# A change to a kernel

A Trainium2 kernel in Tile. Each change is traced through the code before it is run; then its result is given, and at the end why.

## The inputs

From the reference program:

~~~python
D_MODEL = 1024
BATCH = 1
SEQ = 2048
DEPTH = 1
DEC_BATCH = 8
DEC_SEQ = 1
PAST_LEN = 16384
PAGE_SIZE = 128
EPS = 1e-6
D_LRU = D_MODEL
LRU_BLOCKS = 8
LRU_BW = D_LRU // LRU_BLOCKS
LRU_C = 8.0
CONV_W = 4
GLA_HEADS = 4
GLA_DV = D_MODEL // GLA_HEADS
GLA_DK = GLA_DV // 2
GLA_RANK = 16
GLA_TAU = 16.0
GLA_CHUNK = 64
D_GLA = GLA_HEADS * GLA_DV
D_MIX = D_LRU + D_GLA
IN_SIZES = (D_LRU, D_LRU, GLA_HEADS * GLA_DK, GLA_HEADS * GLA_DK, D_GLA, GLA_RANK, D_GLA)
D_IN = sum(IN_SIZES)
SPLITS = [int(s) for s in np.cumsum(IN_SIZES)[:-1]]
kernel_name = "hymba_rglru_gla_adaln_step"
_drawn_inputs = setup_inputs
def setup_inputs(seed: int = 0) -> dict:
    key = jax.random.key(seed)
    ks = jax.random.split(key, 24)
    nrm = lambda k, s, sc: jax.random.normal(k, s, jnp.float32) * sc
    u = jax.random.uniform(ks[14], (DEPTH, D_LRU), jnp.float32, 0.9, 0.999)
    s = u ** (1.0 / LRU_C)
    lru_lambda = jnp.log(s) - jnp.log1p(-s)
    return {
        "x_prompt": nrm(ks[0], (BATCH, SEQ, D_MODEL), 1.0),
        "x_sample": nrm(ks[1], (DEC_BATCH, DEC_SEQ, D_MODEL), 1.0),
        "state_lru_h": nrm(ks[2], (DEPTH, DEC_BATCH, D_LRU), 0.5),
        "state_lru_conv": nrm(ks[3], (DEPTH, DEC_BATCH, CONV_W - 1, D_LRU), 1.0),
        "state_gla": nrm(ks[4], (DEPTH, DEC_BATCH, GLA_HEADS, GLA_DK, GLA_DV), 1.0),
        "c_prompt": nrm(ks[5], (BATCH, D_MODEL), 1.0),
        "c_sample": nrm(ks[6], (DEC_BATCH, D_MODEL), 1.0),
        "g_norm": 1.0 + nrm(ks[7], (DEPTH, D_MODEL), 0.02),
        "w_ada": nrm(ks[8], (DEPTH, D_MODEL, 3 * D_MODEL), 0.5 * D_MODEL ** -0.5),
        "b_ada": nrm(ks[9], (DEPTH, 3 * D_MODEL), 0.02),
        "w_in": nrm(ks[10], (DEPTH, D_MODEL, D_IN), D_MODEL ** -0.5),
        "conv_w": nrm(ks[11], (DEPTH, CONV_W, D_LRU), CONV_W ** -0.5),
        "conv_b": nrm(ks[12], (DEPTH, D_LRU), 0.02),
        "w_gate_x": nrm(ks[13], (DEPTH, LRU_BLOCKS, LRU_BW, LRU_BW), LRU_BW ** -0.5),
        "b_gate_x": nrm(ks[15], (DEPTH, D_LRU), 0.02),
        "w_gate_a": nrm(ks[16], (DEPTH, LRU_BLOCKS, LRU_BW, LRU_BW), LRU_BW ** -0.5),
        "b_gate_a": nrm(ks[17], (DEPTH, D_LRU), 0.02),
        "lru_lambda": lru_lambda,
        "w_gla_g2": nrm(ks[18], (DEPTH, GLA_RANK, GLA_HEADS * GLA_DK), GLA_RANK ** -0.5),
        "b_gla_g2": nrm(ks[19], (DEPTH, GLA_HEADS * GLA_DK), 0.02),
        "g_gla_norm": 1.0 + nrm(ks[20], (DEPTH, GLA_HEADS, GLA_DV), 0.02),
        "w_out": nrm(ks[21], (DEPTH, D_MIX, D_MODEL), D_MIX ** -0.5),
        "g_final": 1.0 + nrm(ks[22], (D_MODEL,), 0.02),
    }
def setup_inputs(seed=0):
    import zlib
    import numpy as np
    out = dict(_drawn_inputs(seed))
    spreads = {}
    factors = {'b_gate_x': 8.0, 'b_gate_a': 8.0, 'b_gla_g2': 5.926, 'g_gla_norm': 8.0, 'g_final': 2.796}
    for name, (base, spread) in spreads.items():
        noise = np.random.default_rng([zlib.crc32(name.encode()), seed]).standard_normal(out[name].shape)
        drawn = base * np.exp(spread * noise) if base else spread * noise
        out[name] = __import__('jax').numpy.asarray(drawn.astype(out[name].dtype))
    for name, factor in factors.items():
        out[name] = (out[name] * factor).astype(out[name].dtype)
    return out
~~~

## The kernel

This version passes the check below. Parts that the changes do not touch are left out, as marked.

~~~python
import heapq
from contextlib import ExitStack, contextmanager
import concourse.bass as bass
import concourse.tile as tile
from concourse import mybir
from concourse._compat import with_exitstack
F32 = mybir.dt.float32
F32R = mybir.dt.float32r
I32 = mybir.dt.int32
AF = mybir.ActivationFunctionType
OP = mybir.AluOpType
P = 128
D = 1024
KT = D // P
T = 2048
TH = T // 2
NS = 8
H = 4
DK = 128
# ... lines 20 to 28 left out
SEGS = ((0, 512), (512, 512))
HEADS = (3, 0, 1, 2)
# ... lines 31 to 36 left out
SLOTS = ({A11: 0, A12: 1, A21: 2, A22: 3, S1: 4, S2: 5, S3: 6, S4: 2},
# ... lines 38 to 41 left out
def hybrid_kernel(ctx, tc, i, o):
    nc = tc.nc
    V, S, G, PE, SP = nc.vector, nc.scalar, nc.gpsimd, nc.tensor, nc.sync
    const = ctx.enter_context(tc.tile_pool(name="const", bufs=1))
    dpool = ctx.enter_context(tc.tile_pool(name="dpool", bufs=1, space=bass.MemoryType.DRAM))
    psum = ctx.enter_context(tc.tile_pool(name="psum", bufs=1, space=bass.MemoryType.PSUM))
    def acc():
        return psum.tile([P, 512], F32, tag="acc", name="acc", bufs=4)
    def tps():
        return psum.tile([P, 512], F32, tag="tp", name="tp", bufs=2)
# ... lines 52 to 57 left out
    od = [dpool.tile([8, P, TH], F32, tag=f"od{n}", name="od") for n in range(2)]
# ... lines 59 to 64 left out
    cp = p1.enter_context(tc.tile_pool(name="cp", bufs=1))
    hnp = p1.enter_context(tc.tile_pool(name="hnp", bufs=1))
    ops = p1.enter_context(tc.tile_pool(name="ops", bufs=1))
    wpx = ExitStack()
    wp = xp = None
    def open_wp():
        nonlocal wp, xp
        wp = wpx.enter_context(tc.tile_pool(name="wp", bufs=2, reuse_waits="tile"))
        for _ in range(3):
            wp.tile([P, 2, 1088], F32R, tag="w", name="place", bufs=3)
        for _ in range(2):
            wp.tile([P, 1088], F32, tag="wr", name="place")
        xp = wpx.enter_context(tc.tile_pool(name="xp", bufs=2, reuse_waits="tile"))
        for _ in range(2):
            xp.tile([P, TH + NS], F32, tag="xt", name="place")
# ... lines 80 to 82 left out
    V.tensor_scalar(ident, jp, 0.0, None, op0=OP.is_equal)
    stT = const.tile([P, KT, 20], F32, name="stT")
# ... lines 85 to 97 left out
    aml = cp.tile([P, 4, P], F32R, tag="aml", name="aml")
    vecT = cp.tile([P, KT, NROW], F32, name="vecT")
    sc = cp.tile([P, KT, 32], F32, tag="sc", name="sc")
# ... lines 101 to 106 left out
    lc2 = cp.tile([P, KT], F32, name="lc2")
    lc4 = cp.tile([P, KT], F32, name="lc4")
# ... lines 109 to 111 left out
    hc = cp.tile([P, KT], F32, name="hc")
    g2s = cp.tile([P, H * DK], F32R, tag="g2s", name="g2s")
    S.copy(g2s, am)
# ... lines 115 to 118 left out
        before = {id(x) for x in traced}
# ... lines 120 to 127 left out
    def rsqrt(pool, out, ss, n, rows, scale):
# ... lines 129 to 131 left out
        V.tensor_scalar(x, ss, scale, EPS, op0=OP.mult, op1=OP.add)
        V.tensor_scalar(t.bitcast(I32), x.bitcast(I32), 1, None, op0=OP.logical_shift_right)
# ... lines 134 to 138 left out
    gls = hnp.tile([P, TH + NS], F32R, tag="gls", name="gls")
    for c in (0, 512, TH + NS - 512):
        S.copy(gls[:, c:c + 512], am)
    hnp.tile([P, PAD], F32, name="pad")
    place = {}
    def new_op(half, op):
        place[op] = ops.tile([P, 2, 4, 512], F32R, tag=f"o{SLOTS[half][op]}", name=f"op{op}")
        return place[op]
    for op in (A11, A12, A21, A22):
        new_op(0, op)
    def part(u, k, c):
        k0, n = (k, 0) if isinstance(k, int) else (k.start, k.stop - k.start)
        t = place[BLOCK[c.start // 512, k0 // 4]]
        c0 = c.start % 512
        return t[:, u, k0 % 4 if n == 0 else slice(k0 % 4, k0 % 4 + n), c0:c0 + c.stop - c.start]
    class Scratch:
# ... lines 155 to 158 left out
        def tile(self, shape, dtype, tag=None, name=None, bufs=1):
            key = tag or name
            n = 1
            for m in shape[1:]:
                n *= m
            size = n // 2 if dtype == mybir.dt.bfloat16 else n
            if key not in self.tags:
                own = []
                for _ in range(bufs):
                    k = next(k for k, u in enumerate(self.used) if u + size <= 4096)
                    own.append((k, self.used[k]))
                    self.used[k] += (size + 7) // 8 * 8
                self.tags[key] = [own, 0, size]
            e = self.tags[key]
            assert size <= e[2], (key, size, e)
            k, a = e[0][e[1] % len(e[0])]
            e[1] += 1
            t = self.places[k][:shape[0], a:a + size]
            if dtype != F32R:
                t = t.bitcast(dtype)
            if len(shape) > 2:
                names = "abcdef"[:len(shape) - 1]
                t = t.rearrange(f"p ({' '.join(names)}) -> p {' '.join(names)}", **dict(zip(names, shape[1:])))
            return t
# ... lines 183 to 200 left out
    def turn(xt, k):
# ... lines 202 to 206 left out
    def apply(pt, t0, k, m, low=True):
# ... lines 208 to 210 left out
        for j, kt in enumerate(k):
            S.activation(f[:, j * w:(j + 1) * w], pt[:, j * w:(j + 1) * w], AF.Identity,
                         scale=Gm[:, kt, 8:9], bias=Sh[:, kt, 8:9])
# ... lines 214 to 221 left out
    def apply_first(pt, k, split):
        split(1)
        f = xp.tile([P, 512], F32, tag="f512", name="hnf").rearrange("p (k t) -> p k t", t=256)
        for j, kt in enumerate(k):
            y = pt[:, j * 256:(j + 1) * 256]
            S.activation(part(0, kt, slice(0, 256)), y, AF.Identity, scale=Gm[:, kt, 8:9], bias=Sh[:, kt, 8:9])
# ... lines 228 to 230 left out
        split(1)
# ... lines 232 to 240 left out
    def sample_cols(raw, n, dst, tmp, bank, units=1):
# ... lines 242 to 245 left out
        S.copy(tmp[:, :n], ps[:, :n])
        def turn():
# ... lines 248 to 250 left out
            for a, (d, scale) in enumerate(dst):
                V.tensor_scalar(d, po[:, a * NS:(a + 1) * NS], scale, None, op0=OP.mult)
        after(units, turn)
    parts = {}
    stores, splits, loads = [], [], []
    def weights(col, n, k0=0, nk=KT, samples=False, both=None, later=False, pieces=1):
# ... lines 257 to 263 left out
        if not known:
            raw = wp.tile([P, 1088], F32, tag="wr", name="wr")[:, :nk * n].rearrange("p (k n) -> p k n", n=n)
            for k in range(0, nk, nk // pieces):
# ... lines 267 to 269 left out
                loads.append(load) if k else load()
        split = []
        for k in range(0, nk, nk // pieces):
            r = slice(k, k + nk // pieces)
            split += [lambda r=r: S.copy(hi[:, r], raw[:, r]),
# ... lines 275 to 279 left out
        else:
            splits.extend(split)
            if not later:
                split_parts()
            parts[col, k0] = dpool.tile([P, 2, nk * n], F32, tag=f"w{col}_{k0}", name="parts")
            stores.append((parts[col, k0], both[:, :, c].bitcast(F32)))
# ... lines 286 to 294 left out
    def take(col, n, k0, nk, raw):
# ... lines 296 to 301 left out
        else:
            with behind(S), behind(V):
                S.copy(hi, raw)
                V.tensor_tensor(lo, raw, hi.bitcast(F32), op=OP.subtract)
            parts[col, k0] = dpool.tile([P, 2, nk * n], F32, tag=f"w{col}_{k0}", name="parts")
            after(0.5, lambda: G.dma_start(parts[col, k0], both[:, :, c].bitcast(F32)))
        return [hi, lo, raw]
    def split_parts(n=2):
        for _ in range(n):
# ... lines 311 to 317 left out
    def value_mm(ps, c, w, n, kts):
        for kt in range(*kts):
            hi, lo, _ = w[kt // 4]
# ... lines 321 to 323 left out
    def project_part(ps, w, kts):
        hi, lo, _ = w
# ... lines 326 to 363 left out
    def constants():
# ... lines 365 to 370 left out
        S.activation(la, la, AF.Exp, scale=-1.0)
        S.activation(la, la, AF.Ln, bias=1.0)
        V.tensor_scalar(lb, vecT[:, :, R_LAM], 0.0, None, op0=OP.min)
        V.tensor_tensor(la, lb, la, op=OP.subtract)
        V.tensor_scalar(lc2, la, 4.0, None, op0=OP.mult)
        V.tensor_scalar(lc4, la, -2.0, None, op0=OP.mult)
# ... lines 377 to 384 left out
        V.tensor_tensor(g2r, g2r, g2h.bitcast(F32), op=OP.subtract)
# ... lines 386 to 389 left out
    def open_rt():
        nonlocal rtp
        rtp = rtx.enter_context(tc.tile_pool(name="rt", bufs=1, side="right"))
    open_rt()
    with tc.tile_pool(name="ada", bufs=1, side="right") as ap:
        wa = []
        def load_ada(c, kts=(0, 4)):
            for kt in kts:
                for n in range(2):
# ... lines 399 to 401 left out
                    wa.append(w)
# ... lines 403 to 419 left out
        wv0.append(weights(V0 + HEADS[0] * DV, DV + RANK, 4, 4, later=True))
        load_ada(3)
        xt45 = [xp.tile([P, TH + NS], F32, tag="xt", name="xt")[:, :D] for t in range(2)]
        for t in range(2):
            SP.dma_start(xt45[t], i["x_prompt"][0, (4 + t) * P:(5 + t) * P])
        wkq0.append(weights(Q0 + HEADS[0] * DK, DK, both=rtp.tile([P, 2, D], F32R, tag="rt", name="wq"), later=True))
# ... lines 426 to 435 left out
        pa = psum.tile([P, 4, P], F32, tag="kv", name="pa", bufs=1)
# ... lines 437 to 457 left out
        with in_order():
# ... lines 459 to 464 left out
            S.activation(s9, pc, AF.Tanh, scale=0.5)
# ... lines 466 to 471 left out
            pt = turn(xt0[0:2], (0, 1))
# ... lines 473 to 479 left out
            lower = apply(turn(xt0[2:4], (0, 1)), 2, (0, 1), 2, False)
            ada(1, (4, KT))
            for c in range(1, 4):
# ... lines 483 to 485 left out
                pt = [turn(xt0, (kt,)) for kt in k]
# ... lines 487 to 498 left out
    def first_head():
# ... lines 500 to 502 left out
        def evict(tt, ps, low=None):
            hi, lo = vh[tt // 4][:, tt % 4], vl[tt // 4][:, tt % 4]
            S.copy(hi, ps[:, :DV])
# ... lines 506 to 510 left out
            else:
                low.append(lower)
            return turn48
        def second(g, u, low=True):
            x = xt0[4 + 2 * g:6 + 2 * g]
            return apply(turn(x, (2 * u, 2 * u + 1)), 4 + 2 * g, (2 * u, 2 * u + 1), 2, low)
# ... lines 517 to 522 left out
        with in_order():
# ... lines 524 to 530 left out
            for tt in range(4):
                value_mm(begun[tt][:, :n], slice(tt * P, (tt + 1) * P), wv0, n, (6, KT))
                ranks.append(evict(tt, begun[tt], low))
# ... lines 534 to 539 left out
            vectors(4, NROW, psum.tile([P, 512], F32, tag="kv", name="pv", bufs=1))
# ... lines 541 to 544 left out
            def middle():
                second(0, 2)
                second(0, 3)
                d1.append(gla_decay(0, h, 0, True))
# ... lines 549 to 572 left out
    def project(w, c0, n, mid=None):
        hi, lo, _ = w
# ... lines 575 to 577 left out
            PE.matmul(ps[:, :n], hi[:, kt], a, start=kt == 0, stop=False)
            PE.matmul(ps[:, :n], hi[:, kt], b, start=False, stop=False)
            PE.matmul(ps[:, :n], lo[:, kt], a, start=False, stop=kt == KT - 1)
            if kt == 3:
                (mid or (lambda: tick(0.5)))()
        return ps[:, :n]
    def spill(y, ct, half, c0, q=S):
        t0 = (half * TH + c0) // P
        q.dma_start(mixd[t0:t0 + 4, :, ct].rearrange("t p c -> p t c"), y.rearrange("p (t c) -> p t c", c=P))
    def late_spill(z, ct, half, c0):
        def go():
            with behind(S):
                spill(z, ct, half, c0)
# ... lines 591 to 597 stand in the diff
    clock = [0, 0]
    def after(units, fn, gla=False):
        clock[1] += 1
        heapq.heappush(pend, (clock[0] + units, clock[1], fn, gla))
    def tick(units=1.0):
        clock[0] += units
        while pend and pend[0][0] <= clock[0]:
            heapq.heappop(pend)[2]()
    def flush():
        while pend:
            heapq.heappop(pend)[2]()
    def flush_gla():
        while any(e[3] for e in pend):
# ... lines 611 to 614 left out
    def ada_gate(room, then):
        pg = acc()
        def step(kt):
# ... lines 618 to 620 left out
            def mm():
# ... lines 622 to 627 left out
                else:
                    gr = room.tile([P, D], F32, tag="x0")[:, :256]
                    S.copy(gr, pg[:, :256])
# ... lines 631 to 634 left out
    def low_dma(out, src):
        with behind(SP):
            SP.dma_start(out, src)
    def out_weights(f, hp, pp, own_g, then):
        def begin(q):
            g = own_g()
            bt = pp.tile([P, 2, 256], F32, tag="p", name="bt", bufs=2)
            with behind(SP):
# ... lines 643 to 645 left out
            def add():
                with behind(V):
# ... lines 648 to 650 left out
        def load(q, m):
            r = hp.tile([P, 2, 2, 256], F32, tag="r", name="r", bufs=2)
            with behind(SP):
# ... lines 654 to 657 left out
        def step(q, m, r, g):
# ... lines 659 to 663 left out
            with behind(V):
                for a in range(2):
                    V.tensor_tensor(r[:, a], r[:, a], g, op=OP.mult)
            def combine():
                with behind(V):
# ... lines 669 to 673 left out
            def high():
                ps = [pp.tile([P, 2, 256], F32R, tag="p", name="p", bufs=2) for _ in parts]
                with behind(S):
                    for p, (n, x) in zip(ps, parts):
                        S.copy(p[:, 0], x)
                if m < 3:
                    ahead.append(load(q, m + 1))
                after(0.5, lambda: lower(ps))
            def lower(ps):
                with behind(V):
# ... lines 684 to 699 left out
    def low_rank(src, r, t0, pool=None):
# ... lines 701 to 706 left out
        def turn48():
            if t0 == TH:
                pt = tps()
            elif q == 0:
# ... lines 711 to 714 left out
            if q == 3 or t0 == TH:
# ... lines 716 to 718 left out
    def sample_values(h, w, n):
# ... lines 720 to 727 left out
        for g in range(4):
            r = slice(32 * g, 32 * g + NS)
            (S.copy if g % 2 else V.tensor_copy)(vs[r, :min(n4, DV - g * n4)], ps[r, :min(n4, DV - g * n4)])
# ... lines 731 to 733 left out
        if n > DV:
            r = slice(96, 96 + NS)
            return low_rank(ps[r, DV - 3 * n4:n4], r, TH)
# ... lines 737 to 739 left out
    def new_values():
        return [[gp.tile([P, 4, DV], F32R, tag=tag, name=tag, bufs=2) for _ in range(2)] for tag in ("vh", "vl")]
    def values(half, h, w):
# ... lines 743 to 746 left out
        for tt in range(8):
# ... lines 748 to 751 left out
            S.copy(hi, ps[:, :DV])
# ... lines 753 to 755 left out
            elif tt == 0:
# ... lines 757 to 761 left out
            if first:
                turns.append(low_rank(ps[:, DV:n], slice(0, P), tt * P))
# ... lines 764 to 768 left out
    def tables():
# ... lines 770 to 772 left out
        with behind(S):
            S.add_instruction(mybir.InstLoadActFuncSet(
                name=nc.get_next_instruction_name(), engine=S.engine, act_func_set_id=LOG_EXP))
    def decay(h, c0, n):
# ... lines 777 to 782 left out
        S.activation(e, ps, AF.Abs, bias=b2)
        V.tensor_scalar(xb, ps, b2, 0.0, op0=OP.add, op1=OP.min)
        tables()
        with behind(S):
            S.activation(e, e, AF.Exp, scale=-1.0)
        S.activation(e, e, AF.Ln, bias=1.0)
        V.tensor_tensor(xb, xb, e, op=OP.subtract)
        return xb
    def gla_decay(half, h, s, begin=None, b=None):
        c0, n = SEGS[s]
# ... lines 793 to 808 left out
        S.activation(f[:, :1 + nch], f[:, :1 + nch], AF.Exp, scale=1.0 / 16)
        V.tensor_tensor(b3, b3, mid[:, :nch, None].to_broadcast([P, nch, P]), op=OP.subtract)
        e2 = gp.tile([P, 512], F32, tag="e", name="e", bufs=2)
        S.activation(e2[:, :npr], b[:, :npr], AF.Exp, scale=-1.0 / 16)
        S.activation(b[:, :npr], b[:, :npr], AF.Exp, scale=1.0 / 16)
        return b, e2, f
    def gla_qk(h, s, wq, wk, dec, pk=None, pq=None):
        c0, n = SEGS[s]
# ... lines 817 to 819 left out
        V.tensor_tensor(e2, pk, e2, op=OP.mult)
# ... lines 821 to 829 left out
    def sample_decay(h):
        smp = gp.tile([P, NS], F32, tag="smp", name="smp", bufs=2)
        S.activation(smp, decay(h, TH, NS), AF.Exp, scale=1.0 / 16)
        return smp
    def gla_start(half, h, s, prep):
        qi, ki, f = prep
        c0, n = SEGS[s]
# ... lines 837 to 848 left out
        S.copy(amh[:, :nch], am[:, :nch])
        V.tensor_tensor(aml[:, :nch], am[:, :nch], amh[:, :nch].bitcast(F32), op=OP.subtract)
        kT = [xp.tile([P, 512], F32R, tag="f512", name="kTh"), gp.tile([P, 512], F32R, tag="kTl", name="kTl")]
        S.copy(kT[0][:, :nch * P], pk[:, :nch * P])
        V.tensor_tensor(kT[1][:, :nch * P], pk[:, :nch * P], kT[0][:, :nch * P].bitcast(F32), op=OP.subtract)
        on = xp.tile([P, TH + NS], F32, tag="xt", name="on")[:, :TH].rearrange("p (c n) -> p c n", n=DV)
# ... lines 855 to 858 left out
    def gla_chunk(half, h, s, c, prep, run, v):
        qi, _, f = prep
        kT, on, ss = run
        first = half == 0 and s == 0 and c == 0
        t = slice(c * P, (c + 1) * P)
        pkv = psum.tile([P, 512], F32, tag="kv", name="pkv", bufs=1)[:, :DV]
        tt = SEGS[s][0] // P + c
# ... lines 866 to 881 left out
    def gla_norm(nch, run):
        _, on, ss = run
# ... lines 884 to 888 left out
    def sample_state(h, smp, b0, st, done, more):
        if b0 == 0:
            st[:] = [cp.tile([P, NS, 32], F32, tag="sc", name="qm"), gp.tile([P, DV], F32, tag="os", name="os")]
# ... lines 892 to 897 left out
        def update():
            with behind(S), behind(V):
                for n in range(4):
                    b = b0 + n
                    V.tensor_copy(qm[:, b, b:b + 1], qks[:, 0, h, b:b + 1])
                    S.activation(s0[:, n], s0[:, n], AF.Copy, scale=smp[:, b:b + 1])
# ... lines 904 to 907 left out
    def sample_out(h, b0, st, s0, done, more):
# ... lines 909 to 916 left out
        V.tensor_tensor(os_, os_, po, op=OP.add)
# ... lines 918 to 920 left out
        def scale():
            rsqrt(gp, rs[:, :1], ss[:, :1], 1, P, 1.0 / DV)
            with behind(V):
                V.tensor_scalar(os_, os_, rs[:, :1], None, op0=OP.mult)
        after(0.5, scale)
        after(2.5, done, True)
        more()
    def gla_turn(h, s, on, done, gap=0):
        def one(dt):
# ... lines 930 to 933 left out
        one(0)
        if gap:
            after(gap, lambda: one(1), True)
        else:
            one(1)
    def silu(z, src):
        log_exp[0] = False
        with behind(S):
            S.activation(z, src, AF.Silu)
# ... lines 943 to 958 left out
    def gla_head(half, h, k, wv=None, w=None):
# ... lines 960 to 1007 left out
        def chunks(s, c):
# ... lines 1009 to 1023 left out
            elif half == 1 and not final:
                after(1.5, lambda: G.dma_start(o[4][0, 0, h], St[h]))
        def keep(s):
            def done(ct, dt, pt):
                ob = gp.tile([P, 512], F32, tag="ob", name="ob", bufs=half + 1)
                S.activation(ob, pt, AF.Copy, scale=vecT[:, ct, R_GG:R_GG + 1])
                S.dma_start(od[half][ct, :, SEGS[s][0]:SEGS[s][0] + 512], ob)
            return done
        def gate(s):
            def done(ct, dt, pt):
                z = zs[s, dt]
                V.scalar_tensor_tensor(z, pt, vecT[:, ct, R_GG:R_GG + 1], z, op0=OP.mult, op1=OP.mult)
                spill(z, 8 + ct, half, SEGS[s][0])
# ... lines 1037 to 1043 left out
        if not wv:
            if h == HEADS[0]:
                pk = project(wk, *SEGS[0])
            dec = gla_decay(half, h, 0)
        if wv:
# ... lines 1049 to 1051 left out
            b = decay(h, *SEGS[1])
# ... lines 1053 to 1055 left out
        else:
            e1, e2, f = dec
            if pk is None:
                pk = project(wk, *SEGS[0])
            V.tensor_tensor(e2, pk, e2, op=OP.mult)
            tick(0.5)
            b = decay(h, *SEGS[1])
            if not final:
                pk = project(wk, *SEGS[1])
                tick(0.5)
            pq = project(got[1], *SEGS[0])
# ... lines 1067 to 1070 left out
            if final:
                pk = project(wk, *SEGS[1])
                tick(0.5)
            pq = project(got[1], *SEGS[1])
# ... lines 1075 to 1081 left out
        if wv:
            with behind(V), behind(S):
# ... lines 1084 to 1086 left out
        if final:
            wz = [weights(ZG + (2 * h + dt) * P, P) for dt in range(2)]
            z = [gp.tile([P, 2, 512], F32, tag=tag, name="z", bufs=2) for tag in ("vh", "vl")]
            for dt in range(2):
                for s in range(2):
                    silu(z[dt][:, s], project(wz[dt], *SEGS[s]))
# ... lines 1093 to 1103 left out
    def split_op(op, ks=(0, 2, 4)):
        t = place[op]
        lo = t[:, 1].bitcast(F32)
        for a, b in zip(ks, ks[1:]):
            S.copy(t[:, 0, a:b], lo[:, a:b])
            V.tensor_tensor(t[:, 1, a:b], lo[:, a:b], t[:, 0, a:b].bitcast(F32), op=OP.subtract)
    def second_rows(sc, ready, then):
        def load(p):
            x = [sc.tile([P, D], F32, tag=f"x{j}") for j in range(2)]
            for j in range(2):
                t0 = TH + (p + 4 * j) * P
                SP.dma_start(x[j], i["x_prompt"][0, t0:t0 + P])
            after(1, lambda: norm(p, x))
        def norm(p, x):
            with behind(S):
                ss = squares(xp, x)
            after(0.5, lambda: scale(p, x, ss))
        def scale(p, x, ss):
            rs = scales(xp, ss, 2)
            def mult():
                with behind(V):
# ... lines 1125 to 1127 left out
        def step(p, x, k):
# ... lines 1129 to 1131 left out
            pt = turn(x, (k, k + 4))
            f = sc.tile([P, 4, P], F32, tag="f", bufs=2)
            for m in range(2):
                S.activation(f[:, 2 * m:2 * m + 2], pt[:, m * 256:(m + 1) * 256].rearrange("p (j t) -> p j t", j=2),
                             AF.Identity, scale=Gm[:, k + 4 * m, 8:9], bias=Sh[:, k + 4 * m, 8:9])
# ... lines 1137 to 1145 left out
            elif p < 3:
# ... lines 1147 to 1150 left out
    def high_low(op, k):
        return [place[op][:, u, k].bitcast(F32) for u in (0, 1)]
    def sums(pool, then):
        def two():
            return [pool.tile([P, 512], F32, tag=tag, name=tag, bufs=2) for tag in ("f", "s")]
        def add(x, a, b, sign=OP.add):
            V.tensor_tensor(x, a, b, op=sign)
        def one(k):
            s1, s2 = two()
            (h11, l11), (h21, l21), (h22, l22) = [high_low(op, k) for op in (A11, A21, A22)]
            with behind(V):
                add(s1, h21, h22)
                add(s1, s1, l21)
            def more():
                with behind(V):
# ... lines 1166 to 1169 left out
            def high():
                with behind(S):
                    for op, x in ((S1, s1), (S2, s2)):
                        S.copy(place[op][:, 0, k], x)
                other(k, s2, low)
            def low():
                with behind(V):
                    for op, x in ((S1, s1), (S2, s2)):
                        t = place[op]
                        V.tensor_tensor(t[:, 1, k], x, t[:, 0, k].bitcast(F32), op=OP.subtract)
            after(0.5, more)
        def other(k, s2, low):
            s3, s4 = two()
            (h11, l11), (h21, l21), (h12, l12) = [high_low(op, k) for op in (A11, A21, A12)]
            with behind(V):
                add(s4, h12, s2, OP.subtract)
                add(s4, s4, l12)
            def last():
                with behind(V):
# ... lines 1189 to 1192 left out
                after(0.5, (lambda: one(k + 1)) if k < 3 else lambda: None)
# ... lines 1194 to 1202 left out
        after(3, lambda: one(0))
    tw = lp = None
    sx = ExitStack()
    def open_s():
        nonlocal tw, lp
        tw = sx.enter_context(tc.tile_pool(name="tw", bufs=1, reuse_waits="tile"))
        for n in range(7):
            if n == 4 and rtp is not None:
                tw.tile([P, KT, 2, P], F32, tag="raw0", name="place")
            if n in (2, 4):
                tw.tile([P, 128], F32, tag=f"gap{n}", name="place")
            tw.tile([P, 2, 4, P], F32R, tag=f"op{n}", name="place")
            if n == 3:
                tw.tile([P, 128], F32, tag=f"gap{n}", name="place")
        for tag in ("p1", "p5"):
            tw.tile([P, 512], F32, tag=tag, name="place")
        lp = sx.enter_context(tc.tile_pool(name="lp", bufs=1, reuse_waits="tile"))
        for _ in range(4):
            lp.tile([P, 512], F32, tag="zs", name="place", bufs=4)
        lp.tile([P, 4, P], F32, tag="t2", name="place")
        lp.tile([P, 512], F32R, tag="xh", name="place")
# ... lines 1224 to 1232 stand in the diff
    def gps():
        banks[0] ^= 1
        return psum.tile([P, 512], F32, tag=("kv", "o")[banks[0]], name="gps", bufs=1)
    class Couple:
        def __init__(self, half, cols, sam):
            self.half, self.cols, self.sam = half, cols, sam
            self.w = [None] * 7
            self.src = None
        raw = None
        def load_raw(self, place=None):
            if self.src is not None or self.raw is not None:
                return
            if place is None:
                place = (tw.tile([P, KT, 2, P], F32, tag="raw0", name="raw") if turns[0] % 2 == 0 else
                         rtp.tile([P, KT, 2, P], F32, tag="rt", name="raw"))
                turns[0] += 1
            self.raw = place
# ... lines 1250 to 1260 left out
        def prepare(self, q, now=False):
# ... lines 1262 to 1266 left out
            def split(q, x):
                w = self.w[q]
                S.copy(w[:, 0], x)
                V.tensor_tensor(w[:, 1], x, w[:, 0].bitcast(F32), op=OP.subtract)
                if self.keep is not None:
                    after(1.5, lambda: SP.dma_start(self.keep[q], w.bitcast(F32)))
            if q == B11:
                self.slot(q)
                split(q, b11)
                (lambda: self.combine(V)) () if now else after(self.wait, self.combine)
            elif q == T2:
                self.slot(q)
# ... lines 1279 to 1285 stand in the diff
                G.tensor_tensor(b11, b21, self.t2, op=OP.subtract)
            else:
                self.slot(q)
                split(q, {B21: b21, T3: b12, B22: b22, T4: b11}[q])
        def combine(self, q=G):
            r = self.raw
            b11, b12, b21, b22 = [r[:, 4 * k:4 * k + 4, b] for k in range(2) for b in range(2)]
            if self.half == 0:
                tmp = am.rearrange("p c t -> p (c t)")
                if turns[3]:
                    turns[3] = 0
                    tmp = lp.tile([P, 512 + 4], F32, tag="xa", name="tmp")
                sample_cols(lambda kt: r[:, kt].rearrange("p b n -> p (b n)"), 2 * P,
                            [(zsam[:, n], 1.0) for n in self.sam], tmp, acc, self.wait)
            t = self.t2 = lp.tile([P, 4, P], F32, tag="t2", name="t2")
# ... lines 1301 to 1306 left out
        def product(self, q):
            if q == 0:
                self.x = acc()
            elif q == 1:
                self.y = tps()
            elif q == 2:
                self.zz = acc()
            ps = getattr(self, ("x", "y", "zz", "x", "y", "zz", "y")[q])
            t, w = place[q], self.w[q]
# ... lines 1316 to 1319 left out
            if q == 0:
                self.p1 = tw.tile([P, 512], F32, tag="p1", name="p1")
                S.copy(self.p1, self.x)
            elif q == 1:
                V.tensor_tensor(self.y, self.y, self.p1, op=OP.add)
            elif q == 2:
                self.p5 = tw.tile([P, 512], F32, tag="p5", name="p5")
                S.copy(self.p5, self.zz)
                V.tensor_tensor(self.zz, self.y, self.p5, op=OP.add)
            elif q == 3:
                self.begin()
                self.block(0, 0, self.x)
            elif q == 4:
                V.tensor_tensor(self.x, self.y, self.p5, op=OP.add)
                self.block(1, 1, self.x)
            elif q == 5:
# ... lines 1336 to 1338 left out
        def zs(self):
# ... lines 1340 to 1342 left out
            return lp.tile([P, 512], F32, tag="zs", name="zs", bufs=4)
    o_places = [gls[:, :512].bitcast(F32), gls[:, 512:TH].bitcast(F32), am.rearrange("p c t -> p (c t)")]
    class Zg(Couple):
        def __init__(self, half, h):
            super().__init__(half, [ZG + (2 * h + dt) * P for dt in range(2)], (2 * h, 2 * h + 1))
            self.h, self.o = h, []
            n = KT + HEADS.index(h)
            if half == 0:
                self.keep = wtd[n]
            else:
                self.src = wtd[n]
        def product(self, q):
            for n in {1: (0, 1), 2: (2,), 5: (3,)}.get(q, ()):
                if n == 3:
                    x = (lp.tile([P, 512], F32, tag="t2", name="o4") if self.turn == 1 else
# ... lines 1358 to 1365 stand in the diff
                else:
                    x = o_places[n]
                self.o.append(x)
                self.load_o(n)
            super().product(q)
        turn = 0
        def load_o(self, n):
            s, dt = ((0, 0), (1, 1), (0, 1), (1, 0))[n]
            low_dma(self.o[n], od[self.half][2 * self.h + dt, :, SEGS[s][0]:SEGS[s][0] + 512])
        def block(self, s, dt, src):
            z = self.zs()
            silu(z, src)
            c0 = SEGS[s][0]
            V.tensor_tensor(z, z, self.o[((0, 0), (1, 1), (0, 1), (1, 0)).index((s, dt))], op=OP.mult)
            late_spill(z, 8 + 2 * self.h + dt, self.half, c0)
    smp_lru = {}
    class Lru(Couple):
        def __init__(self, half, j):
            super().__init__(half, (XA + j * P, ZA + j * P), (16 + j, 8 + j))
            self.j, self.res = j, []
            if half == 0:
                self.keep = wtd[j]
            else:
                self.src = wtd[j]
        def begin(self):
            wg = (amh, aml)[turns[2] % 2].rearrange("p (u g) n -> p u g n", u=2)
            turns[2] += 1
            self.wgh, self.wgl = wg[:, 0], wg[:, 1]
            low_dma(wg.bitcast(F32), gated_w[:, self.j])
        def t_(self, tag):
            return lp.tile([P, TH], F32, tag=tag, name=tag)
        def block(self, s, n, src):
            if n == 1:
                z = self.zs()
                silu(z, src)
# ... lines 1401 to 1411 stand in the diff
                else:
# ... lines 1413 to 1419 stand in the diff
            for k in range(3):
# ... lines 1421 to 1434 stand in the diff
                ps = gps()
                both.append((ps, out, bias))
                PE.matmul(ps, wgh[:, g], xh, start=True, stop=False)
                PE.matmul(ps, wgl[:, g], xh, start=False, stop=False)
# ... lines 1439 to 1462 stand in the diff
                return
            c0 = SEGS[s][0]
            V.tensor_tensor(z, self.res[0][:, c0:c0 + 512], z, op=OP.mult)
            late_spill(z, self.j, self.half, c0)
    def wide(x):
        return x.to_broadcast([P, KT, NS])
    def samples_conv():
        x = smp_lru
        f = fs.rearrange("p k n -> p (k n)")
        def small(n):
            return f[:, n * 64:n * 64 + 64]
        def grid(y):
            return y.rearrange("p (k n) -> p k n", n=NS)
        xa = zsam[:, 16:24]
        x["cv"], x["t"], x["a"], x["b"] = [grid(small(n)) for n in range(4)]
        x["h"], x["l"] = [grid(g2s[:, n * 64:n * 64 + 64]) for n in range(2)]
        cs = vecT[:, :, R_CONV:R_CONV + 24].rearrange("p j (b k) -> p j b k", k=3)
        V.tensor_tensor(x["cv"], xa, wide(vecT[:, :, R_CW + 3:R_CW + 4]), op=OP.mult)
        V.tensor_tensor(x["cv"], x["cv"], wide(vecT[:, :, R_CB:R_CB + 1]), op=OP.add)
        for k in range(3):
            V.tensor_tensor(x["t"], cs[:, :, :, k], wide(vecT[:, :, R_CW + k:R_CW + k + 1]), op=OP.mult)
            V.tensor_tensor(x["cv"], x["cv"], x["t"], op=OP.add)
        V.tensor_copy(x["h"], x["cv"])
        V.tensor_tensor(x["l"], x["cv"], x["h"].bitcast(F32), op=OP.subtract)
        V.tensor_copy(stT[:, :, 4:12], xa)
        x["n"] = 0
    def sample_gates(t):
        x, j = smp_lru, t.j
        for g, bias in enumerate((hbx, hba)):
            ps = gps()[:, :NS]
            PE.matmul(ps, t.wgh[:, g], x["h"][:, j], start=True, stop=False)
            PE.matmul(ps, t.wgh[:, g], x["l"][:, j], start=False, stop=False)
            PE.matmul(ps, t.wgl[:, g], x["h"][:, j], start=False, stop=True)
            S.activation((zsam[:, 16:24], x["t"])[g][:, j], ps, AF.Tanh, bias=bias[:, j:j + 1], scale=0.5)
# ... lines 1497 to 1499 left out
    def samples_lru():
        x = smp_lru
        tx, tg, cv = zsam[:, 16:24], x["t"], x["cv"]
        a, b = x["a"], x["b"]
        with behind(S), behind(V):
            V.scalar_tensor_tensor(a, tg, 1.0, wide(lc2[:, :, None]), op0=OP.add, op1=OP.mult)
            V.scalar_tensor_tensor(b, tg, 1.0, wide(lc4[:, :, None]), op0=OP.add, op1=OP.mult)
            S.activation(a, a, AF.Exp)
            S.activation(b, b, AF.Tanh)
            S.activation(tg, zsam[:, 8:16], AF.Tanh, scale=0.5)
            S.activation(b, b, AF.Sqrt, scale=0.25)
        after(1, samples_lru_end)
    def samples_lru_end():
        x = smp_lru
        tx, tg, cv = zsam[:, 16:24], x["t"], x["cv"]
        a, b = x["a"], x["b"]
        with behind(V):
            samples_lru_mix(tx, tg, cv, a, b)
    def samples_lru_mix(tx, tg, cv, a, b):
        V.scalar_tensor_tensor(tx, tx, 1.0, cv, op0=OP.add, op1=OP.mult)
        V.scalar_tensor_tensor(b, a, 1.0, b, op0=OP.add, op1=OP.mult)
        V.tensor_tensor(tx, tx, b, op=OP.mult)
        V.tensor_tensor(a, a, vecT[:, :, R_H0:R_H0 + NS], op=OP.mult)
        V.tensor_tensor(a, a, tx, op=OP.add)
        V.tensor_copy(stT[:, :, 12:20], a)
        V.scalar_tensor_tensor(tg, tg, 1.0, zsam[:, 8:16], op0=OP.add, op1=OP.mult)
        V.scalar_tensor_tensor(mixs[:, :8], a, 0.5, tg, op0=OP.mult, op1=OP.mult)
    def gate_weights(r):
# ... lines 1528 to 1531 left out
        with behind(SP):
            SP.dma_start(raw[:, :, 0], i["w_gate_x"][0, j].rearrange("j d e -> d j e"))
            SP.dma_start(raw[:, :, 1], i["w_gate_a"][0, j].rearrange("j d e -> d j e"))
        def split():
            with behind(S), behind(V):
                S.copy(wg[:, :, 0], raw)
                V.tensor_tensor(wg[:, :, 1], raw, wg[:, :, 0].bitcast(F32), op=OP.subtract)
            after(1.5, lambda: G.dma_start(gated_w[:, j], wg.bitcast(F32)))
            after(2, (lambda: gate_weights(r + 1)) if r < 3 else first_raw)
        after(2, split)
    def low_op(*a, units=1):
        with behind(SP):
            split = load_op(*a)
        after(units, split)
    def couples(cs, lead=5, at={}):
        n = len(cs)
        for k in (1, 2):
            cs[-k].turn = k
# ... lines 1550 to 1553 left out
        for m in range(n):
            uses += [(m, 2), (m, 3)]
            if m + 1 < n:
                uses.append((m + 1, 0))
            uses += [(m, 4), (m, 5)]
            if m + 1 < n:
                uses.append((m + 1, 1))
            uses.append((m, 6))
# ... lines 1562 to 1582 left out
    def first_raw():
        with behind(SP):
            lru0[0].load_raw(rtp.tile([P, KT, 2, P], F32, tag="rt", name="raw"))
    w = None
    for k, h in enumerate(HEADS):
        w = gla_head(0, h, k, wv0 if k == 0 else None, w)
        if k == 0:
# ... lines 1590 to 1592 left out
            sums(sc2, lambda: ready.append(1))
# ... lines 1594 to 1599 left out
    zg0.more = [None] * 3 + [lambda: lp.tile([P, 512 + 4], F32, tag="xa", name="zs")[:, :512]]
# ... lines 1601 to 1610 left out
    with behind(SP):
        for op, n in ((A21, 1), (A22, 3)):
            load_op(1, op, fd[n])
    def late_split(op, ks):
        with behind(V), behind(S):
# ... lines 1616 to 1620 left out
    def samples_silu():
        log_exp[0] = False
        with behind(V), behind(S):
            S.activation(z, zsam[:, :8], AF.Tanh, scale=0.5)
# ... lines 1625 to 1629 left out
    scs.append(Scratch(3))
# ... lines 1631 to 1648 left out
    def load_w(f, q, place):
        w = wts[f, q] = (wo.tile([P, 2, 4, 512], F32R, tag="w7", name="w") if place == 7 else
                         ops.tile([P, 2, 4, 512], F32R, tag=f"o{(0, 2, 6, 5, 3, 4, 1)[place]}", name="w"))
# ... lines 1652 to 1668 left out
    def early_rows():
        r = [lp.tile([P, TH], F32, tag=tag, name="r").rearrange("p (q k t) -> p q k t", q=2, k=4) for tag in ("tx", "a")]
# ... lines 1671 to 1676 left out
        def add(n):
            with behind(S), behind(V):
                S.copy(early[n][:, 0], lo[n])
# ... lines 1680 to 1682 left out
            after(0.5, lambda: split(n))
        def split(n):
            with behind(S), behind(V):
                S.copy(early[2 + n][:, 0], r[n][:, 0])
                V.tensor_tensor(early[2 + n][:, 1], r[n][:, 0], early[2 + n][:, 0].bitcast(F32), op=OP.subtract)
# ... lines 1688 to 1691 left out
    after(3, lambda: out_weights(1, owp, owp, lambda: lp.tile([P, 2, 256], F32, tag="t2", name="g"), lambda: done.append(1)))
# ... lines 1693 to 1699 left out
    def hi_part(t, k=slice(0, 4), src=None):
        S.copy(t[:, 0, k], (low(t) if src is None else src)[:, k])
# ... lines 1702 to 1713 left out
    class Pair:
# ... lines 1715 to 1733 left out
        def split(self, q):
            self.hi(q)
            self.lower(q)
# ... lines 1737 to 1740 left out
            self.a21 = cp.tile([P, 4, P], F32, tag="aml", name="a21")
# ... lines 1742 to 1746 left out
        def combos(self, i):
# ... lines 1748 to 1751 left out
            elif i == 1:
                V.tensor_tensor(self.stage(S3, 2), self.lo(A11), self.a21, op=OP.subtract)
            elif i == 2:
                self.hi(S2)
                self.lower(A11)
            elif i == 3:
# ... lines 1758 to 1761 left out
            elif i == 4:
                self.split(A12)
                self.hi(S3)
            elif i == 5:
# ... lines 1766 to 1768 left out
            else:
                self.lower(S4)
                self.split(A22)
# ... lines 1772 to 1794 left out
        def product(self, q, c=slice(0, 512), done=True):
# ... lines 1796 to 1810 left out
            if done:
                free.append(self.a[q][0])
        def sums(self, q, c=slice(0, 512)):
# ... lines 1814 to 1818 left out
            if q == 0:
                self.p1 = cp.tile([P, 1, 512], F32, tag=("am", "amh")[self.n % 2], name="p1")
                S.copy(self.p1[:, 0], self.x)
                return
            if self.n < 2 and q == 3:
                S.copy(z[:, n], ps)
# ... lines 1825 to 1848 left out
    def inverse_root(sm, ss, m, n, b=None):
        v, y, t = [sm[:m, 4 + 4 * k:4 + 4 * k + n] for k in range(3)]
        if b is None:
            V.tensor_scalar(v, ss, 1.0 / D, EPS, op0=OP.mult, op1=OP.add)
            S.activation(y, v, AF.Sqrt)
        else:
            S.activation(y, ss, AF.Sqrt, scale=1.0 / D, bias=b)
            V.scalar_tensor_tensor(v, ss, 1.0 / D, b, op0=OP.mult, op1=OP.add)
        V.reciprocal(y, y)
        V.tensor_tensor(t, y, y, op=OP.mult)
        V.scalar_tensor_tensor(t, t, -0.5, v, op0=OP.mult, op1=OP.mult)
        V.scalar_tensor_tensor(y, t, 1.5, y, op0=OP.add, op1=OP.mult)
        return y
    def last_rows(x, before):
# ... lines 1863 to 1878 left out
        V.scalar_tensor_tensor(z[0], z[0], y, gfin, op0=OP.mult, op1=OP.mult)
# ... lines 1880 to 1888 left out
        S.activation(u[:, c[2]], u[:, c[2]], AF.Copy, scale=y)
# ... lines 1890 to 1893 left out
    def places(tag, n, dt=F32):
        wo.tile([P, n], dt, tag=tag, name="place")
# ... lines 1896 to 1909 left out
        return (hnp if n == 0 else cp).tile([P, D], F32, tag=("gls", "st")[n], name="raw")
# ... lines 1911 to 1914 left out
    def sample_rows(q):
        for n in range(2):
            sraws.append(raw(n))
# ... lines 1918 to 1924 left out
    def sample_end(step):
# ... lines 1926 to 1929 left out
        elif step == 1:
# ... lines 1931 to 1933 left out
        elif step == 2:
            for g in range(4):
                r = slice(32 * g, 32 * g + NS)
                S.copy(smp["ev"][r], pss[r])
        elif step < 5:
            n = step - 3
            c = slice(n * 512, (n + 1) * 512)
            pt = psum.tile([P, 512], F32, tag="kv", name="pt", bufs=1)
            PE.matmul(pt[:NS], sel2[:, n], smp["ev"], start=True, stop=True)
            V.tensor_tensor(smp["g"][:NS, c], pt[:NS], smp["g"][:NS, c], op=OP.mult)
        elif step == 5:
# ... lines 1945 to 1955 left out
    def state_outputs(n):
        pt = psum.tile([P, 512], F32, tag="kv", name="pt", bufs=1)
        for k in range(4):
            PE.transpose(pt[:20, k * P:(k + 1) * P], stT[:, n * 4 + k], ident)
# ... lines 1960 to 1962 left out
        S.copy(sr[:20, n * 512:(n + 1) * 512], pt[:20])
# ... lines 1964 to 1977 left out
        x.a21 = cp.tile([P, 4, P], F32, tag="aml", name="a21") if x is x0 else part(0)
# ... lines 1979 to 1981 left out
    def first_loads():
        with behind(SP):
# ... lines 1984 to 1991 left out
        for x in (x0, x1):
            V.tensor_tensor(x.stage(S1, 2 * x.n), x.a21, x.lo(A22), op=OP.add)
            x.split(S1)
# ... lines 1995 to 2006 left out
        V.tensor_tensor(x.s[S3], x.s[S3], x.a21, op=OP.subtract)
# ... lines 2008 to 2010 left out
        V.tensor_tensor(x.s[S4], x.s[S4], x.s[S3], op=OP.add)
# ... lines 2012 to 2020 left out
    at(0, 4, later(split_w, 0, T4), later(x0.split, A22), later(pairs[2].combos, 0), later(x1.split, A22))
# ... lines 2022 to 2026 left out
    for n in range(2, 16):
# ... lines 2028 to 2035 left out
        elif 2 < n < 8:
# ... lines 2037 to 2044 left out
    for q in range(8):
# ... lines 2046 to 2048 left out
        elif k:
# ... lines 2050 to 2069 left out
    before = None
# ... lines 2071 to 2106 left out
~~~

## The check

Each version is built for the chip and then run in the instruction-level simulator with its race detector on. The run must end, and the outputs must be finite and agree with the reference within bounds. A version can fail by a data race, a semaphore race, a deadlock, NaN or inf, wrong values, a read of memory that it has not written, or a refusal by the build. The simulator fills memory that was never written with NaN and refuses most reads of bytes that still belong to an earlier tile. Tile gives a tile its slot at its first write; tiles of one tag take their slots in the order in which the code first writes them, while other ready work may be reordered; a deadlock over slots is found when the kernel is built. The race detector takes semaphore waits and drains, with what follows from them, as order. Queue order serves between TensorE's matmuls and transposes, except in the row-tile case below; on another engine it does not order a compute instruction's write after an earlier compute instruction's read, whatever the distance. It also counts as data races, when nothing orders them, two engines on one PSUM bank and 32-partition quadrant, reads included; two matmuls from different row tiles of one tiling mode into one bank and quadrant; and two Pool instructions in which different Q7 cores both read or both write the same 16 partitions, the cores being counted from each operand's start partition. A wait on an engine's compute instruction covers its earlier compute instructions. Most reads of SBUF or PSUM bytes last written under another tensor's name are refused, padding included.

## Change 1, to the kernel above

~~~diff
--- before.py
+++ after.py
@@ -591,7 +591,7 @@
         if half:
             spill(z, ct, half, c0, G)
         else:
-            after(0.5, go)
+            after(0.75, go)
     def behind(q):
         return tc.issue_after(next(x for x in reversed(list(nc.cur_bb.bb.instructions)) if x.engine == q.engine))
     pend = []
@@ -1224,9 +1224,11 @@
         for tag in ("tx", "tg", "a"):
             lp.tile([P, TH], F32, tag=tag, name="place")
         lp.tile([P, 128], F32, tag="gap", name="place")
-        for _ in range(2):
-            lp.tile([P, TH], F32, tag="cv", name="place", bufs=2)
-        lp.tile([P, 512], F32R, tag="xl", name="place")
+        for n in range(2):
+            lp.tile([P, 512], F32, tag=f"cv{n}", name="place")
+        lp.tile([P, 512], F32R, tag="xh1", name="place")
+        for tag in ("xl", "xl1"):
+            lp.tile([P, 512], F32R, tag=tag, name="place")
         lp.tile([P, 512 + 4], F32, tag="xa", name="place")
         lp.tile([P, 1], F32, tag="one", name="place")
     banks, turns = [0], [0, 0, 0, 1]
@@ -1279,7 +1281,7 @@
                 if now:
                     split(q, self.t2)
                 else:
-                    after(0.5, lambda: split(q, self.t2))
+                    after(1, lambda: split(q, self.t2))
             elif q == T1:
                 self.slot(q)
                 split(q, b11)
@@ -1358,8 +1360,7 @@
                          lp.tile([P, 512], F32R, tag="xh", name="o4").bitcast(F32))
                 elif n < 2 and self.turn == 2:
                     if n == 0:
-                        self.cv = (lp.tile([P, TH], F32, tag="tg", name="o") if self.half else
-                                   lp.tile([P, TH], F32, tag="cv", name="o", bufs=2))
+                        self.cv = lp.tile([P, TH], F32, tag="tg", name="o")
                     x = self.cv[:, n * 512:(n + 1) * 512]
                 elif n == 2 and self.turn == 1:
                     x = lp.tile([P, 512], F32R, tag="xl", name="o").bitcast(F32)
@@ -1401,11 +1402,11 @@
                 after(2, lambda: self.out(s, z))
             else:
                 self.conv(s, src)
-                after((2.5, 2)[s], lambda: self.gates(s))
+                after((3.5, 2)[s], lambda: self.gates(s))
         def conv(self, s, src):
             j = self.j
             if s == 0:
-                self.cv = lp.tile([P, TH], F32, tag="cv", name="cv", bufs=2)
+                self.cv, self.x2 = [None] * 2, [None] * 2
                 self.xa = lp.tile([P, 512 + 4], F32, tag="xa", name="xa")
                 if self.half == 0:
                     V.memset(self.xa[:, :3], 0.0)
@@ -1413,7 +1414,8 @@
                     V.tensor_copy(self.xa[:, :3], xac[:, j])
             else:
                 V.tensor_copy(self.xa[:, :3], self.xa[:, 512:515])
-            xa, cv = self.xa, self.cv[:, SEGS[s][0]:SEGS[s][0] + 512]
+            xa = self.xa
+            cv = self.cv[s] = lp.tile([P, 512], F32, tag=f"cv{s}", name="cv")
             cw = [vecT[:, j, R_CW + k:R_CW + k + 1] for k in range(4)]
             S.copy(xa[:, 3:515], src)
             S.activation(cv, src, AF.Identity, scale=cw[3], bias=vecT[:, j, R_CB:R_CB + 1])
@@ -1421,14 +1423,15 @@
                 V.scalar_tensor_tensor(cv, xa[:, k:k + 512], cw[k], cv, op0=OP.mult, op1=OP.add)
             if s == 1:
                 V.tensor_copy(xac[:, j] if self.half == 0 else stT[:, j, 0:3], xa[:, 512:515])
-            self.xh, self.xl = [lp.tile([P, 512], F32R, tag=tag, name=tag) for tag in ("xh", "xl")]
-            S.copy(self.xh, cv)
-            V.tensor_tensor(self.xl, cv, self.xh.bitcast(F32), op=OP.subtract)
+            xh, xl = self.x2[s] = [lp.tile([P, 512], F32R, tag=tag, name=tag)
+                                   for tag in (("xh", "xl"), ("xh1", "xl1"))[s]]
+            S.copy(xh, cv)
+            V.tensor_tensor(xl, cv, xh.bitcast(F32), op=OP.subtract)
         def gates(self, s):
-            j, cv, xh, xl, wgh, wgl = self.j, self.cv, self.xh, self.xl, self.wgh, self.wgl
+            j, cv, (xh, xl), wgh, wgl = self.j, self.cv[s], self.x2[s], self.wgh, self.wgl
             if s == 0:
-                self.tx, self.tg = self.t_("tx"), self.t_("tg")
-            tx, tg = self.tx, self.tg
+                self.tx, self.tg, self.a = [self.t_(tag) for tag in ("tx", "tg", "a")]
+            tx, tg, a = self.tx, self.tg, self.a
             c = slice(SEGS[s][0], SEGS[s][0] + 512)
             both = []
             for g, (out, bias) in enumerate(((tx, hbx), (tg, hba))):
@@ -1439,24 +1442,26 @@
             for g, (ps, out, bias) in enumerate(both):
                 PE.matmul(ps, wgh[:, g], xl, start=False, stop=True)
                 S.activation(out[:, c], ps, AF.Tanh, bias=bias[:, j:j + 1], scale=0.5)
+            S.activation(a[:, c], tg[:, c], AF.Tanh, bias=lc4[:, j:j + 1], scale=lc4[:, j:j + 1])
+            V.scalar_tensor_tensor(tx[:, c], tx[:, c], 1.0, cv, op0=OP.add, op1=OP.mult)
             if s == 0:
                 return
             if self.half == 1:
                 sample_gates(self)
-            a = self.t_("a")
             one = lp.tile([P, 1], F32, tag="one", name="one")
             with behind(S):
-                S.activation(a, tg, AF.Exp, bias=lc2[:, j:j + 1], scale=lc2[:, j:j + 1])
-                S.activation(tg, tg, AF.Tanh, bias=lc4[:, j:j + 1], scale=lc4[:, j:j + 1])
-                S.activation(tg, tg, AF.Sqrt, scale=0.25)
-                S.activation(one, tg[:, :1], AF.Silu)
-            V.scalar_tensor_tensor(tx, tx, 1.0, cv, op0=OP.add, op1=OP.mult)
-            V.scalar_tensor_tensor(tg, a, 1.0, tg, op0=OP.add, op1=OP.mult)
-            V.tensor_tensor(tx, tx, tg, op=OP.mult)
-            h = tg
-            V.tensor_tensor_scan(h, a, tx, 0.0 if self.half == 0 else hc[:, j:j + 1], op0=OP.mult, op1=OP.add)
-            V.tensor_copy(hc[:, j:j + 1] if self.half == 0 else stT[:, j, 3:4], h[:, TH - 1:TH])
-            self.res.append(h)
+                S.activation(tg, tg, AF.Exp, bias=lc2[:, j:j + 1], scale=lc2[:, j:j + 1])
+                S.activation(a, a, AF.Sqrt, scale=0.25)
+                S.activation(one, a[:, :1], AF.Silu)
+            after(0.5, self.scan)
+        def scan(self):
+            j, tx, tg, a = self.j, self.tx, self.tg, self.a
+            with behind(V):
+                V.scalar_tensor_tensor(a, tg, 1.0, a, op0=OP.add, op1=OP.mult)
+                V.tensor_tensor(tx, tx, a, op=OP.mult)
+                V.tensor_tensor_scan(a, tg, tx, 0.0 if self.half == 0 else hc[:, j:j + 1], op0=OP.mult, op1=OP.add)
+                V.tensor_copy(hc[:, j:j + 1] if self.half == 0 else stT[:, j, 3:4], a[:, TH - 1:TH])
+            self.res.append(a)
         def out(self, s, z):
             if not self.res:
                 after(0.5, lambda: self.out(s, z))
~~~

### Trace

1. The hunks, in order.
 - `late_spill`: the half-0 spill delay goes from 0.5 to 0.75 tick units.
 - `open_s`: two `cv` slots of TH floats and one `xl` become `cv0`, `cv1`, `xh1`, `xl`, `xl1`, each of 512 floats.
 - `prepare`, T2: the split delay goes from 0.5 to 1.
 - `Zg.product`: `turn == 2` takes tag `tg` in both halves; before, half 0 took `cv`.
 - `Lru.block`: `gates(0)` is due 3.5 units after the conv instead of 2.5.
 - `conv`: `cv`, `xh`, `xl` become separate tiles per segment, kept in `self.cv[s]` and `self.x2[s]`.
 - `gates`: `a` is requested in `gates(0)`. The second Tanh and the `(tx+1)*cv` product run per segment. Exp now writes `tg`, and Sqrt works in `a`.
 - `scan`: the Vector tail becomes a callback 0.5 unit later, and `h` now lies in `a`.

2. Space. Before: 2 x 4096 + 2048 = 10240 bytes per partition for `cv` and `xl`. After: 2 x 2048 for `cv0`/`cv1`, 2048 for `xh1`, 2 x 2048 for `xl`/`xl1`, again 10240. The pool does not grow, and `xa` and `one` keep their offsets. Every new tile() call has the shape of its placeholder: [P, 512] F32 for `cv{s}`, [P, 512] F32R for the four high/low tiles.

3. Does the new arithmetic equal the old? Old: a = exp(lc2*tg + lc2), b = sqrt(0.25*tanh(lc4*tg + lc4)), then (a + 1)*b, times (tx + 1)*cv, then a scan with a. New: `a[:, c]` takes the tanh of each segment, `tg` becomes the Exp in place, `a` becomes the Sqrt, and `V.scalar_tensor_tensor(a, tg, 1.0, a, ...)` gives (exp + 1)*sqrt. The scan then multiplies by `tg` and adds `tx`. Tanh reads `tg` in both segments before Exp overwrites it, because Exp stands after the `if s == 0: return`. The values agree, and `res` holds `a` = h, from which `hc` or `stT` takes column TH - 1.

4. Is every byte written first? `gates(0)` writes `tx`, `tg`, `a` on 0..511 and `gates(1)` writes 512..1023. The full-width Exp and Sqrt run only at s = 1. `cv` is written by the Identity activation and `xh` by the S copy before `xl` is computed. `self.cv, self.x2 = [None] * 2` is set at s = 0, and `self.cv[1]` in conv(1), before `gates(1)`. The scan output overwrites `a`, which is not an operand of that scan (`tg` and `tx` are). All operands of the S and V instructions are SBUF except the PSUM `src` and `ps` read by ScalarE, with one PSUM input each. Closed.

5. Order within one Lru, m. The visible `uses` order is (m,3), (m+1,0), (m,4), (m,5), (m+1,1), (m,6), (m+1,2), (m+1,3). The tick per product is in lines left out; one unit after each product is taken as a working figure. The block at (m,3) makes `gates(0)` due at 3.5, so it is met after three more products, ahead of (m+1,1) and of conv(1) at (m,6). `gates(1)` follows (m,6) by 2, so `self.tx`, `self.tg` and `self.a` exist by then. Even a conv(1) before `gates(0)` would be safe for the data, since the segments no longer share `xh` and `xl`. `wgh`/`wgl` alternate between `amh` and `aml`, so `begin` of m+1 does not touch m's weights.

6. Order between Lru m and m+1. With (m,6) at 0, `gates(1)` is met at tick 2, `scan` at tick 3, and `out` retries every 0.5 until `if not self.res` is false, at tick 3 or 4. `gates(0)` of m+1, whose conv stands at (m+1,3) after tick 2, is due at 5.5 and met at tick 6. So the first write of the next `tx`, `tg`, `a` is traced after the last read of m's `a`, and no S edge can hold that read behind a waiting write. This explains 3.5: with the old 2.5 it would be met at tick 5, closer to the later `out`. `cv0` of m is read for the last time in `gates(0)` of m, before conv(0) of m+1. `cv1` and `xh1` are read at tick 2, and conv(1) of m+1 comes some seven products after conv(1) of m.

7. Can `zs` with four slots stall? An Lru holds two, written at (m,4) and (m,5). Its `out` is met by tick 4 and its spill, 0.75 later, by tick 5. If m+1 is a Zg it requests at (m+1,3), (m+1,4), (m+1,5) and (m+1,6); the third needs a freed slot, and so does the fourth unless `more` gives it another place, and on this figure both stand after tick 5. A finer tick would move both. The edge that could hurt is `with behind(S): spill(...)` placed after a silu waiting for that same slot; on the figure used it does not arise.

8. Does the T2 split at 1 unit come too late? `self.slot(q)` gives the tile at once and the split fills it. `lead=5` prepares several products ahead, and the delay grows by only half a unit, so product T2 still follows. The `t2` tile is next rewritten by the next couple's combine or by the last Zg's o4 request at product 5. The G instruction only reads `self.t2`, so both readers may stand in either order.

9. Can `tg` for the Zg with `turn == 2` in half 0 make a cycle? The request comes at product 1 of cs[-2], just before (cs[-3], 6). If cs[-3] is a Zg, no Lru holds `tg` and nothing waits. If it is an Lru, step 5 puts its `gates(0)` before that product, so the Lru takes the slot first and the SP load waits for its `scan`. That scan needs the PE, S and V work of product 6. `low_dma` adds an edge only among SP instructions, so a cycle needs product 6 or `begin` to wait on a later SP load. The lists of couples are left out, so this cannot be fully closed. Half 1 already used `tg` this way.

10. Zg's `self.cv[:, n * 512:(n + 1) * 512]` still gets a TH-wide tile, since `tg` has TH floats. Tag `xl` for the last Zg and tag `xh` for the other Zgs are free no later than before. `early_rows` takes `tx` and `a`. `a` now lives until `out`, a later release than before, while `early_rows` prepares output work for the end; its place in the schedule is left out. Tile orders the reuse, so only a cycle could hurt.

11. Engines. In `scan`, `behind(V)` names the last Vector instruction traced, which precedes the callback, so the edge points backward. `behind(S)` in `gates(1)` likewise points at an earlier instruction. The Trainium skill's VectorE page warns that same-engine read after write is not safe without a wait; here every access is a Tile tile, so Tile records those dependencies and emits the waits. The two `gps` banks keep their number of users, and each accumulation group still opens with `start=True`.

12. Weighing. Values, written bytes, space and operand rules close on printed lines. What stays possible is a slot cycle (D), first over `tg` in half 0, then over `zs` with the later spill. The riskiest new access is the Zg load into `tg`. Backward-pointing edges and `gates(0)` being due before product 1 close it on the tick assumed. The forecast is a pass, with deadlock as the remaining risk.

Verdict before the run: it passes the check (chance of passing: 70 in 100).

### Result

The version deadlocked.

~~~text
DeadlockException: Deadlock detected!
Tile scratch_6285 (needed by I-6937, InstDMACopy from kernel.py::897) is waiting for a slot of tag 'o3' of pool 'ops' (bufs=1); all of that tag's slots are held by op6_149.
Tile qm_7508 (needed by I-7510, InstMemset from kernel.py::892) is waiting for a slot of tag 'sc' of pool 'cp' (bufs=1); all of that tag's slots are held by qm_6933.
Tile a21_11614 (needed by I-11616, InstDMACopy from kernel.py::1985) is waiting for a slot of tag 'aml' of pool 'cp' (bufs=1); all of that tag's slots are held by aml_125.
Tile raw_11618 (needed by I-11620, InstDMACopy from kernel.py::1985) is waiting for a slot of tag 'gls' of pool 'hnp' (bufs=1); all of that tag's slots are held by gls_141.
Tile tg_5989 (needed by I-6000, InstActivation from kernel.py::1444) is waiting for a slot of tag 'tg' (without tag= or offset=, a tile's tag is its name) of pool 'lp' (bufs=1); all of that tag's slots are held by o_5915.
Tile gps_6048 (needed by I-6049, InstMatmult from kernel.py::1440) is waiting for a slot of tag 'kv' of pool 'psum' (bufs=1); all of that tag's slots are held by gps_5994.
Tile p5_6167 (needed by I-6168, InstTensorCopy from kernel.py::1329) is waiting for a slot of tag 'p5' (without tag= or offset=, a tile's tag is its name) of pool 'tw' (bufs=1); all of that tag's slots are held by p5_5984.
If the tiles on a line above must be live at the same time, raise bufs= for their tag or give some of them another tag.
  line 2109, in kernel: nc = build({n: inputs[n].shape for n in _INS})
  line 2102, in build: with tile.TileContext(nc) as tc:
~~~

## Trying a fix

`tg_5989`, first written by I-6000 in `gates(0)`, finds `tg` held by `o_5915`, the load of the `turn == 2` Zg. `p5_5984` lies just before it, so `gates(0)` likely follows (m+1,2): a use ticks 0.5, not 1, and step 9's order fails. The Zg frees `tg` only after product 4, while `gps_6048` waits for a bank that waits for I-6000. The change of tag for half 0 set it off. An earlier `gates(0)` would leave `scan` behind the Zg's multiply of `o`. A repair needs places already written and freed by `gates(0)`: `cv0` and `xl`. By the same ticks, the Zg's third `zs` at product 5 likely precedes the Lru's spill, traced behind S; `zg0.more` can give it `cv1`.

~~~diff
--- before.py
+++ after.py
@@ -1359,4 +1359,7 @@
                     x = (lp.tile([P, 512], F32, tag="t2", name="o4") if self.turn == 1 else
                          lp.tile([P, 512], F32R, tag="xh", name="o4").bitcast(F32))
+                elif n < 2 and self.turn == 2 and self.half == 0:
+                    x = (lp.tile([P, 512], F32, tag="cv0", name="o") if n == 0 else
+                         lp.tile([P, 512], F32R, tag="xl", name="o").bitcast(F32))
                 elif n < 2 and self.turn == 2:
                     if n == 0:
@@ -1603,5 +1606,6 @@
     open_s()
     zg0 = Zg(0, 0)
-    zg0.more = [None] * 3 + [lambda: lp.tile([P, 512 + 4], F32, tag="xa", name="zs")[:, :512]]
+    zg0.more = [None] * 2 + [lambda: lp.tile([P, 512], F32, tag="cv1", name="zs"),
+                             lambda: lp.tile([P, 512 + 4], F32, tag="xa", name="zs")[:, :512]]
     couples(lru0[:3] + [Zg(0, 3)] + lru0[3:] + [zg0, Zg(0, 1)], at={(0, 0): lambda: low_op(0, S4, sd[1])})
     flush()
~~~

Both loads now wait only for `gates(0)` of the Lru before, which is traced ahead of product 3 where `o` is first read, and conv(1) uses other tags. `cv1` is freed by `gates(1)`, before product 5. Space does not change. The risks are an SP load queued behind the waiting one, the left-out reading of `more`, and another Zg whose `zs` meets the later spill. A pass is somewhat more likely than not. Chance of passing: 62 in 100.

The patched version passed the check.

The run confirms that moving half 0's loads off `tg`, together with the `cv1` hunk, ends the deadlock; it was not run on a chip. The patch cures the fault and keeps the change. "A repair needs places already written and freed by `gates(0)`" is too strong: `o_places[0]` and `o_places[1]` also avoid the tag, though whether they are free at that point rests on left-out lines. The `zs` stall is a guess at left-out lines and ticks. No run tested the `cv1` hunk alone, so its need is not proven.

## Why change 1 failed

Tile's rule is that tiles of one tag get the one slot in code order, so the Zg that asks first holds `tg` until its multiplies by `self.o` have run. Its release also needs `silu`, issued under `with behind(S)` behind the latest ScalarE instruction traced, likely the waiting Tanh or a later one. Before the change, half 0 used `cv` with two slots, a tag that `gates` did not request.

On a chip. The build stops while the instructions are being ordered, so no program exists and nothing reaches a chip.

The trace in hindsight. Step 9 found the right buffer but ruled that the Lru "takes the slot first", using step 5's assumed tick of one unit per product. With half units, seven products from (m,3) through (m+1,2) make 3.5, so `gates(0)` also falls past conv(1) at (m,6), and step 5's placing of it ahead of both was false.

The diff argued against whole units. Moving the spill from 0.5 to 0.75, or the T2 split from 0.5 to 1, would move neither callback to another tick if the clock moved one unit at a time, and `tick(0.5)` is printed elsewhere. Step 9 should have tried the finer tick, as step 7 did in passing.

Step 9 also limited the cycle to "product 6 or `begin`" and overlooked the edge of `silu`. Step 12 took the backward edges named in step 11 as closing the risk, but a backward edge to an instruction waiting for a slot can close a cycle. Step 6's tick numbers fall with the same assumption. The `zs` stall of step 7 is not in the message. The patched version keeps the spill delay but gives `zg0` another place, so its pass does not settle whether that stall was real.

To carry over. When a change lets a tile share a one-slot tag with tiles that a delayed callback requests, work out the request order under each tick size the delays allow. Then check whether the holder's release depends on the waiting instruction, through a `behind` edge, a slot or a data dependency.
